# Attention stage: where the tensor engine issues the output-tile transpose relative to the probability transposes that share its PSUM bank

A Trainium2 kernel in raw Bass, reviewed for correctness before it was run.

## The reference

~~~python
import math
import jax, jax.numpy as jnp
from jax import lax
import numpy as np
D_MODEL = 1024
BATCH = 1
SEQ = 1024
DEPTH = 2
GRID_W = 64
CTX_LEN = 256
D_MIX = 2 * D_MODEL
SSD_HEADS = 16
SSD_HEAD_DIM = 64
SSD_WIDTH = SSD_HEADS * SSD_HEAD_DIM
SSD_GROUPS = 4
SSD_HPG = SSD_HEADS // SSD_GROUPS
SSD_STATE = 128
SSD_GN = SSD_GROUPS * SSD_STATE
SSD_XBC = SSD_WIDTH + 2 * SSD_GN
SSD_DT = 2 * SSD_HEADS
SSD_CHUNK = 128
SHORT_CONV = 3
DIFF_HEADS = 4
DIFF_DIM = 64
DIFF_WIDTH = DIFF_HEADS * 2 * DIFF_DIM
DIFF_SCALE = DIFF_DIM ** -0.5
Q_BLOCK = 128
ROPE_BASE = 10000.0
ROPE_FREQS = DIFF_DIM // 4
HY_WIDTH = D_MIX - SSD_WIDTH - DIFF_WIDTH
HY_ORDER = 2
HY_BANDS = 16
HY_EMB = 1 + 2 * HY_BANDS
HY_HIDDEN = 64
HY_DECAY_FAST = 0.3
HY_DECAY_SLOW = 1.5
HY_DECAY_TARGET = 1e-2
HY_MIN_DECAY = math.log(HY_DECAY_TARGET) / HY_DECAY_SLOW
HY_MAX_DECAY = math.log(HY_DECAY_TARGET) / HY_DECAY_FAST
IN_SIZES = (SSD_WIDTH, SSD_XBC, SSD_DT, DIFF_WIDTH, DIFF_WIDTH, DIFF_WIDTH, DIFF_WIDTH, 3 * HY_WIDTH, HY_WIDTH)
IN_SPLITS = tuple(int(s) for s in np.cumsum(IN_SIZES)[:-1])
N_IN = sum(IN_SIZES)
ALPHA = (2 * DEPTH) ** 0.25
BETA = (8 * DEPTH) ** -0.25
LN_EPS = 1e-5
RMS_EPS = 1e-6
F32 = jnp.float32
kernel_name = "hybrid_ssd_diffattn_hyena_dit"
def _layer_norm(x):
    xf = x.astype(F32)
    xc = xf - jnp.mean(xf, -1, keepdims=True)
    var = jnp.mean(xc * xc, -1, keepdims=True)
    return (xc * lax.rsqrt(var + LN_EPS)).astype(x.dtype)
def _rms_norm(x):
    xf = x.astype(F32)
    return (xf * lax.rsqrt(jnp.mean(xf * xf, -1, keepdims=True) + RMS_EPS)).astype(x.dtype)
def _centred_dwconv(u, w, b):
    pad = w.shape[0] // 2
    y = lax.conv_general_dilated(u, w[:, None, :].astype(u.dtype), (1,), [(pad, pad)],
                                 dimension_numbers=('NWC', 'WIO', 'NWC'),
                                 feature_group_count=u.shape[-1])
    return y + b
def _axial_rope_tables(L, dtype):
    rows = L // GRID_W
    row = jnp.repeat(jnp.arange(rows), GRID_W).astype(F32)
    col = jnp.tile(jnp.arange(GRID_W), rows).astype(F32)
    inv = ROPE_BASE ** (-jnp.arange(ROPE_FREQS, dtype=F32) / ROPE_FREQS)
    ar = row[:, None] * inv
    ac = col[:, None] * inv
    shp = (L, 1, 1, ROPE_FREQS)
    return (jnp.cos(ar).reshape(shp).astype(dtype), jnp.sin(ar).reshape(shp).astype(dtype),
            jnp.cos(ac).reshape(shp).astype(dtype), jnp.sin(ac).reshape(shp).astype(dtype))
def _rot_half(x, cos, sin):
    x1, x2 = jnp.split(x, 2, axis=-1)
    return jnp.concatenate([x1 * cos - x2 * sin, x2 * cos + x1 * sin], -1)
def _apply_axial_rope(x, rope):
    cr, sr, cc, sc = rope
    x_row, x_col = jnp.split(x, 2, axis=-1)
    return jnp.concatenate([_rot_half(x_row, cr, sr), _rot_half(x_col, cc, sc)], -1)
def _ssd_chunked(x, dt, a, bm, cm, h0):
    b, L, g, r, p = x.shape
    n = bm.shape[-1]
    q = SSD_CHUNK
    nc = L // q
    xc = x.reshape(b, nc, q, g, r, p)
    dtc = dt.reshape(b, nc, q, g, r).astype(F32)
    bc = bm.reshape(b, nc, q, g, n)
    cc = cm.reshape(b, nc, q, g, n)
    la = jnp.cumsum(dtc * a, axis=2)
    seg = la[:, :, :, None] - la[:, :, None, :]
    tri = jnp.tril(jnp.ones((q, q), bool))[:, :, None, None]
    decay = jnp.exp(jnp.where(tri, seg, -jnp.inf))
    cb = jnp.einsum('bclgn,bcsgn->bclsg', cc, bc).astype(F32)
    w = cb[..., None] * decay * dtc[:, :, None]
    y_diag = jnp.einsum('bclsgr,bcsgrp->bclgrp', w.astype(x.dtype), xc)
    to_end = jnp.exp(la[:, :, -1:] - la) * dtc
    states = jnp.einsum('bcsgn,bcsgr,bcsgrp->bcgrpn', bc, to_end.astype(x.dtype), xc)
    chunk_decay = jnp.exp(la[:, :, -1])
    def step(h, inp):
        dec, st = inp
        return h * dec[..., None, None] + st, h
    h_final, h_start = lax.scan(step, h0.astype(F32),
                                (jnp.moveaxis(chunk_decay, 1, 0), jnp.moveaxis(states, 1, 0).astype(F32)))
    h_start = jnp.moveaxis(h_start, 0, 1)
    y_off = jnp.einsum('bclgn,bcgrpn->bclgrp', cc, h_start.astype(x.dtype)) * jnp.exp(la)[..., None].astype(x.dtype)
    return (y_diag + y_off).reshape(b, L, g, r, p), h_final
def _ssd_prepare(xbc, dt_raw, conv_w, conv_b, dt_bias):
    B, L = xbc.shape[:2]
    xbc = jax.nn.silu(_centred_dwconv(xbc, conv_w, conv_b))
    xs, bm, cm = jnp.split(xbc, [SSD_WIDTH, SSD_WIDTH + SSD_GN], axis=-1)
    xs = xs.reshape(B, L, SSD_GROUPS, SSD_HPG, SSD_HEAD_DIM)
    bm = bm.reshape(B, L, SSD_GROUPS, SSD_STATE)
    cm = cm.reshape(B, L, SSD_GROUPS, SSD_STATE)
    dt = jax.nn.softplus(dt_raw.reshape(B, L, 2, SSD_HEADS).astype(F32) + dt_bias.astype(F32))
    dt = dt.reshape(B, L, 2, SSD_GROUPS, SSD_HPG)
    return xs, bm, cm, dt
def _ssd_bidir(lat, ctx, a_log, d_skip, need_ctx):
    xs, bm, cm, dt = lat
    xsc, bmc, cmc, dtc = ctx
    B = xs.shape[0]
    a = -jnp.exp(a_log.astype(F32)).reshape(2, SSD_GROUPS, SSD_HPG)
    h0 = jnp.zeros((B, SSD_GROUPS, SSD_HPG, SSD_HEAD_DIM, SSD_STATE), F32)
    flip = lambda t: jnp.flip(t, 1)
    yc_f, hc_f = _ssd_chunked(xsc, dtc[:, :, 0], a[0], bmc, cmc, h0)
    y_f, _ = _ssd_chunked(xs, dt[:, :, 0], a[0], bm, cm, hc_f)
    yc_b, hc_b = _ssd_chunked(flip(xsc), flip(dtc[:, :, 1]), a[1], flip(bmc), flip(cmc), h0)
    y_b, _ = _ssd_chunked(flip(xs), flip(dt[:, :, 1]), a[1], flip(bm), flip(cm), hc_b)
    dsk = d_skip.reshape(SSD_GROUPS, SSD_HPG, 1)
    y = y_f + flip(y_b) + dsk * xs
    yc = (yc_f + flip(yc_b) + dsk * xsc) if need_ctx else None
    return y, yc
def _diff_scores(q, k, v, lam):
    s = jnp.einsum('bqhmd,bkhmd->bhmqk', q, k).astype(F32) * DIFF_SCALE
    p = jax.nn.softmax(s, axis=-1)
    attn = p[:, :, 0] - lam * p[:, :, 1]
    return jnp.einsum('bhqk,bkhe->bqhe', attn.astype(v.dtype), v)
def _diff_attention(q, k, v, qc, kc, vc, lam_vecs, layer_idx, rope, need_ctx):
    B, L = q.shape[:2]
    Lc = qc.shape[1]
    shp = (DIFF_HEADS, 2, DIFF_DIM)
    q = _apply_axial_rope(q.reshape(B, L, *shp), rope)
    k = _apply_axial_rope(k.reshape(B, L, *shp), rope)
    v = v.reshape(B, L, DIFF_HEADS, 2 * DIFF_DIM)
    qc = qc.reshape(B, Lc, *shp)
    kc = kc.reshape(B, Lc, *shp)
    vc = vc.reshape(B, Lc, DIFF_HEADS, 2 * DIFF_DIM)
    lv = lam_vecs.astype(F32)
    lam_init = 0.8 - 0.6 * math.exp(-0.3 * layer_idx)
    lam = jnp.exp(jnp.sum(lv[0] * lv[1])) - jnp.exp(jnp.sum(lv[2] * lv[3])) + lam_init
    k_all = jnp.concatenate([kc, k], axis=1)
    v_all = jnp.concatenate([vc, v], axis=1)
    nb = L // Q_BLOCK
    q_blocks = jnp.moveaxis(q.reshape(B, nb, Q_BLOCK, *shp), 1, 0)
    o = lax.map(lambda qb: _diff_scores(qb, k_all, v_all, lam), q_blocks)
    o = jnp.moveaxis(o, 0, 1).reshape(B, L, DIFF_HEADS, 2 * DIFF_DIM)
    out = (_rms_norm(o) * (1.0 - lam_init)).reshape(B, L, DIFF_WIDTH)
    out_c = None
    if need_ctx:
        oc = _diff_scores(qc, kc, vc, lam)
        out_c = (_rms_norm(oc) * (1.0 - lam_init)).reshape(B, Lc, DIFF_WIDTH)
    return out, out_c
def _hyena_kernels_fft(L, filt):
    w1, b1, w2, b2, w3, b3, freq = [t.astype(F32) for t in filt]
    t = jnp.linspace(0.0, 1.0, L, dtype=F32)[:, None]
    wpos = (2.0 * math.pi / L) * jnp.arange(L, dtype=F32)[:, None]
    bands = jnp.linspace(1e-4, HY_BANDS - 1, HY_BANDS, dtype=F32)
    feats = jnp.concatenate([t, jnp.cos(wpos * bands), -jnp.sin(wpos * bands)], -1)
    hdn = jnp.sin(freq * (feats @ w1 + b1))
    hdn = jnp.sin(freq * (hdn @ w2 + b2))
    hf = (hdn @ w3 + b3).reshape(L, 2, HY_ORDER, HY_WIDTH)
    deltas = jnp.abs(jnp.linspace(HY_MIN_DECAY, HY_MAX_DECAY, HY_WIDTH, dtype=F32))
    hf = hf * jnp.exp(-t * deltas)[:, None, None, :]
    kern = jnp.concatenate([hf[:, 0], jnp.zeros((1, HY_ORDER, HY_WIDTH), F32), jnp.flip(hf[1:, 1], 0)], 0)
    kern = kern * lax.rsqrt(jnp.sum(kern * kern, 0, keepdims=True) + RMS_EPS)
    return jnp.fft.rfft(kern, axis=0)
def _fft_long_conv(u, kf, bias):
    L = u.shape[1]
    uf = jnp.fft.rfft(u.astype(F32), n=2 * L, axis=1)
    y = jnp.fft.irfft(uf * kf, n=2 * L, axis=1)[:, :L]
    return (y + bias.astype(F32) * u.astype(F32)).astype(u.dtype)
def _hyena(proj, conv_w, conv_b, filt, bias):
    L = proj.shape[1]
    v, x1, x2 = jnp.split(_centred_dwconv(proj, conv_w, conv_b), 3, axis=-1)
    kf = _hyena_kernels_fft(L, filt)
    z = x1 * _fft_long_conv(v, kf[:, 0], bias[0])
    return x2 * _fft_long_conv(z, kf[:, 1], bias[1])
def _trunk_layer(h, hc, mod, mod_c, w_in, ssd_conv_w, ssd_conv_b, dt_bias, a_log, d_skip, ssd_norm_w,
                 lam_vecs, hy_conv_w, hy_conv_b, hy_filt, hy_bias, w_out, ln_g, ln_b,
                 layer_idx, rope, need_ctx):
    B, L = h.shape[:2]
    Lc = hc.shape[1]
    shift, scale, gate = jnp.split(mod[:, None, :], 3, axis=-1)
    shift_c, scale_c, gate_c = jnp.split(mod_c, 3, axis=-1)
    u = _layer_norm(h) * (1.0 + scale) + shift
    uc = _layer_norm(hc) * (1.0 + scale_c) + shift_c
    z, xbc, dtr, q, k, v, gd, hp, gh = jnp.split(u @ w_in, IN_SPLITS, axis=-1)
    zc, xbcc, dtrc, qc, kc, vc, gdc, hpc, ghc = jnp.split(uc @ w_in, IN_SPLITS, axis=-1)
    ssd_lat = _ssd_prepare(xbc, dtr, ssd_conv_w, ssd_conv_b, dt_bias)
    ssd_ctx = _ssd_prepare(xbcc, dtrc, ssd_conv_w, ssd_conv_b, dt_bias)
    y_ssd, yc_ssd = _ssd_bidir(ssd_lat, ssd_ctx, a_log, d_skip, need_ctx)
    o_ssd = _rms_norm(y_ssd.reshape(B, L, SSD_WIDTH) * jax.nn.silu(z)) * ssd_norm_w
    o_diff, oc_diff = _diff_attention(q, k, v, qc, kc, vc, lam_vecs, layer_idx, rope, need_ctx)
    o_diff = o_diff * jax.nn.silu(gd)
    o_hy = _hyena(hp, hy_conv_w, hy_conv_b, hy_filt, hy_bias) * jax.nn.silu(gh)
    o = jnp.concatenate([o_ssd, o_diff, o_hy], axis=-1) @ w_out
    h_new = _layer_norm(ALPHA * h + gate * o) * ln_g + ln_b
    if not need_ctx:
        return h_new, None
    oc_ssd = _rms_norm(yc_ssd.reshape(B, Lc, SSD_WIDTH) * jax.nn.silu(zc)) * ssd_norm_w
    oc_diff = oc_diff * jax.nn.silu(gdc)
    oc_hy = _hyena(hpc, hy_conv_w, hy_conv_b, hy_filt, hy_bias) * jax.nn.silu(ghc)
    oc = jnp.concatenate([oc_ssd, oc_diff, oc_hy], axis=-1) @ w_out
    hc_new = _layer_norm(ALPHA * hc + gate_c * oc) * ln_g + ln_b
    return h_new, hc_new
def setup_inputs(seed: int = 0) -> dict:
    key = jax.random.key(seed)
    ks = jax.random.split(key, 32)
    nrm = lambda kk, shape, s: jax.random.normal(kk, shape, F32) * s
    dt0 = jnp.exp(jax.random.uniform(ks[9], (DEPTH, 2, SSD_HEADS), F32, math.log(1e-3), math.log(1e-1)))
    return {
        "x": nrm(ks[0], (BATCH, SEQ, D_MODEL), 1.0),
        "c": nrm(ks[1], (BATCH, D_MODEL), 1.0),
        "ctx": nrm(ks[2], (BATCH, CTX_LEN, D_MODEL), 1.0),
        "c_ctx": nrm(ks[3], (D_MODEL,), 1.0),
        "w_ada": nrm(ks[4], (DEPTH, D_MODEL, 3 * D_MODEL), 0.5 * D_MODEL ** -0.5),
        "b_ada": nrm(ks[5], (DEPTH, 3 * D_MODEL), 0.02),
        "w_in": nrm(ks[6], (DEPTH, D_MODEL, N_IN), D_MODEL ** -0.5),
        "ssd_conv_w": nrm(ks[7], (DEPTH, SHORT_CONV, SSD_XBC), SHORT_CONV ** -0.5),
        "ssd_conv_b": nrm(ks[8], (DEPTH, SSD_XBC), 0.02),
        "ssd_dt_bias": dt0 + jnp.log(-jnp.expm1(-dt0)),
        "ssd_a_log": jnp.log(jax.random.uniform(ks[10], (DEPTH, 2, SSD_HEADS), F32, 1.0, 16.0)),
        "ssd_d": 1.0 + nrm(ks[11], (DEPTH, SSD_HEADS), 0.1),
        "ssd_norm_w": 1.0 + nrm(ks[12], (DEPTH, SSD_WIDTH), 0.02),
        "diff_lambda": nrm(ks[13], (DEPTH, 4, DIFF_DIM), 0.1),
        "hy_conv_w": nrm(ks[14], (DEPTH, SHORT_CONV, 3 * HY_WIDTH), SHORT_CONV ** -0.5),
        "hy_conv_b": nrm(ks[15], (DEPTH, 3 * HY_WIDTH), 0.02),
        "hy_w1": nrm(ks[16], (DEPTH, HY_EMB, HY_HIDDEN), HY_EMB ** -0.5),
        "hy_b1": nrm(ks[17], (DEPTH, HY_HIDDEN), 0.1),
        "hy_w2": nrm(ks[18], (DEPTH, HY_HIDDEN, HY_HIDDEN), HY_HIDDEN ** -0.5),
        "hy_b2": nrm(ks[19], (DEPTH, HY_HIDDEN), 0.1),
        "hy_w3": nrm(ks[20], (DEPTH, HY_HIDDEN, 2 * HY_ORDER * HY_WIDTH), HY_HIDDEN ** -0.5),
        "hy_b3": nrm(ks[21], (DEPTH, 2 * HY_ORDER * HY_WIDTH), 0.02),
        "hy_freq": 1.0 + nrm(ks[22], (DEPTH, HY_HIDDEN), 0.1),
        "hy_bias": nrm(ks[23], (DEPTH, HY_ORDER, HY_WIDTH), 0.5),
        "w_out": nrm(ks[24], (DEPTH, D_MIX, D_MODEL), BETA * D_MIX ** -0.5),
        "ln_g": 1.0 + nrm(ks[25], (DEPTH, D_MODEL), 0.02),
        "ln_b": nrm(ks[26], (DEPTH, D_MODEL), 0.02),
    }
def reference(x, c, ctx, c_ctx, w_ada, b_ada, w_in, ssd_conv_w, ssd_conv_b, ssd_dt_bias, ssd_a_log, ssd_d,
              ssd_norm_w, diff_lambda, hy_conv_w, hy_conv_b, hy_w1, hy_b1, hy_w2, hy_b2, hy_w3, hy_b3,
              hy_freq, hy_bias, w_out, ln_g, ln_b):
    h, hc = x, ctx
    rope = _axial_rope_tables(x.shape[1], x.dtype)
    sc = jax.nn.silu(c)
    scc = jax.nn.silu(c_ctx)
    for l in range(DEPTH):
        mod = sc @ w_ada[l] + b_ada[l]
        mod_c = scc @ w_ada[l] + b_ada[l]
        hy_filt = (hy_w1[l], hy_b1[l], hy_w2[l], hy_b2[l], hy_w3[l], hy_b3[l], hy_freq[l])
        h, hc = _trunk_layer(h, hc, mod, mod_c, w_in[l], ssd_conv_w[l], ssd_conv_b[l], ssd_dt_bias[l],
                             ssd_a_log[l], ssd_d[l], ssd_norm_w[l], diff_lambda[l], hy_conv_w[l],
                             hy_conv_b[l], hy_filt, hy_bias[l], w_out[l], ln_g[l], ln_b[l],
                             l, rope, l < DEPTH - 1)
    return h
_drawn_inputs = setup_inputs
def setup_inputs(seed=0):
    import zlib
    import numpy as np
    out = dict(_drawn_inputs(seed))
    spreads = {}
    factors = {'ctx': 8.0,
     'c_ctx': 5.565,
     'ssd_conv_b': 8.0,
     'ssd_d': 8.0,
     'ssd_norm_w': 8.0,
     'diff_lambda': 8.0,
     'hy_conv_b': 2.674}
    for name, (base, spread) in spreads.items():
        noise = np.random.default_rng([zlib.crc32(name.encode()), seed]).standard_normal(out[name].shape)
        drawn = base * np.exp(spread * noise) if base else spread * noise
        out[name] = __import__('jax').numpy.asarray(drawn.astype(out[name].dtype))
    for name, factor in factors.items():
        out[name] = (out[name] * factor).astype(out[name].dtype)
    return out
~~~

## The kernel before

This version failed with a data race:

~~~text
PsumBankConflict: PSUM bank conflict (core 0): Activation READ(l0_at_pT) and the earlier PE WRITE(l0_at_pT) both use PSUM bank 6, partitions 0-31, and nothing orders them: the earlier instruction is PE instruction #4460 and engine Activation is only synchronized with PE instructions through #4459. Two engines may not access one 2048-byte PSUM bank within the same 32-partition quadrant at the same time, reads included and whether or not their bytes overlap (here partitions 0-127 on PE and 0-127 on Activation): the bank is one single-ported RAM per partition and the hardware does not arbitrate. On trn2 the NEFF runs to completion and NRT reports TRAINIUM_NC_ERROR_TYPE_PSUM_COLLISION (NRT_EXEC_COMPLETED_WITH_ERR, code 1004), a colliding read can return corrupted data and a colliding Activation or DVE write is mostly dropped; measured for every pairing of a PE write, an Activation read or write and a DVE read or write in one block, clean across quadrants and across banks. Order the two with a semaphore wait, or put them on different banks. (neuron-cc's scheduler fences such pairs, in a pass concourse does not run; Tile serializes the accesses to each PSUM bank.)
[cut]
~~~

Parts that the change does not touch are left out, as marked.

~~~python
import math
from contextlib import ExitStack, contextmanager
import numpy as np
import concourse.bass as bass
from concourse import mybir
F32 = mybir.dt.float32
F32R = mybir.dt.float32r
ACT = mybir.ActivationFunctionType
ALU = mybir.AluOpType
AX = mybir.AxisListType
P = 128
D = 1024
KD = D // P
LAT, CTX = 1024, 256
T = CTX + LAT
TT = T // P
CT = CTX // P
DEPTH = 2
GRID_W = 64
HEADS, HD = 16, 64
GROUPS, HPG, NS = 4, 4, 128
AH, AD = 4, 64
HYW = 512
ORDER = 2
BANDS, EMB, HID = 16, 33, 64
D_MIX = 2048
KM = D_MIX // P
SSD_TILES = HEADS * HD // P
SCALE = AD ** -0.5
ALPHA = (2 * DEPTH) ** 0.25
LN_EPS, RMS_EPS = 1e-5, 1e-6
BANK = 512
GW = 512
SIN_RANGE = 1.5 * 2.0 ** 23
# ... lines 35 to 107 left out
def stage(nc, *names):
    with ExitStack() as ctx:
        sems = [ctx.enter_context(nc.semaphore(n)) for n in names]
        yield ctx, sems
        nums = sorted(s.num for s in sems)
        starts = [n for n in nums if n - 1 not in nums]
        for first in starts:
            last = first
# ... lines 116 to 118 left out
def sb(nc, ctx, name, shape, dtype=F32):
    return ctx.enter_context(nc.sbuf_tensor(name, list(shape), dtype))
def ps(nc, ctx, name, cols):
    return ctx.enter_context(nc.psum_tensor(name, [P, cols], F32))
PASSES = ((0, 0), (1, 0), (0, 1))
def halves(lo, n):
    return [(c, min(BANK, n - c)) for c in range(lo, n, BANK)]
def norm_stage(nc, tag, u_hi, u_lo, ident, src_lat, src_ctx, c, c_ctx, w_ada, b_ada, mod_dram):
    NCH = 3 * D // GW
# ... lines 128 to 248 left out
def repeat(engine, times, body):
    if times == 1:
        body(0)
    else:
        with engine.Fori(0, times) as turn:
            body(turn)
def project_stage(nc, tag, u_hi, u_lo, w_in, runs, convs, swap, cos_d, sin_d):
    HW = GW // 2
    n_taps = sum(bias.shape[0] // P for _, bias in convs)
    with stage(nc, tag + "w0_in", tag + "w1_in", tag + "tables_in", tag + "w_rounded", tag + "w_split", tag + "pad_ready", tag + "acc_ready", tag + "acc_free",
# ... lines 259 to 275 left out
        STG_LAT = CTX + 2
# ... lines 277 to 424 left out
def v_dt_stage(nc, tag, u_hi, u_lo, w_in, tri, ident, dt_bias, a_log, v_d, la_d, small):
    la, dt, to_end, whole = (small[:, i] for i in range(4))
    H2 = 2 * HEADS
    with stage(nc, tag + "wv_in", tag + "wdt_in", tag + "wdt_split", tag + "wv_rounded", tag + "wv_split", tag + "vec_in", tag + "v_mm", tag + "v_copied", tag + "v_out", tag + "dt_mm",
# ... lines 429 to 444 left out
        N = TT * H2
# ... lines 446 to 475 left out
                                           start=(k == n == 0), stop=(k == KD - 1 and n == 2))
                    mm.then_inc(v_mm, 1)
                pe.wait_ge(dve_step, 7)
                da = tmp[:, 3].rearrange("p (t h) -> p t h", h=H2)
                pe.matmul(lam[:, :, 0:HEADS], tri[:, 0], da[:, :, 0:HEADS], start=True, stop=True)
                pe.matmul(lam[:, :, HEADS:H2], tri[:, 1], da[:, :, HEADS:H2], start=True, stop=True)
                pe.matmul(pl[:, BANK:BANK + N], tri[:, 2], tmp[:, 3], start=True, stop=True).then_inc(la_mm, 1)
                pe.wait_ge(la_ready, 1)
                for t in range(TT):
                    mm = pe.transpose(pt[0:H2, t * P:(t + 1) * P], la[:, t], ident[:, :])
                mm.then_inc(laT_mm, 1)
            @block.gpsimd
            def _(pool):
                pool.wait_ge(wv_in, 16)
                for k in range(0, KD):
                    pool.tensor_copy(wv_s[0][:, k], wv[:, k]).then_inc(wv_rounded, 1)
                    pool.wait_ge(wv_rounded, k + 1)
                    pool.tensor_tensor(wv_s[1][:, k], wv[:, k], wv_s[0][:, k], ALU.subtract).then_inc(wv_split, 1)
            @block.scalar
            def _(act):
                act.wait_ge(vec_in, 32)
                act.activation(alog[:], alog[:], ACT.Exp).then_inc(act_step, 1)
                act.wait_ge(dve_step, 2)
                act.activation(tmp[:, 1], tmp[:, 1], ACT.Exp, scale=-1.0).then_inc(act_step, 1)
                act.wait_ge(act_step, 2)
                act.activation(tmp[:, 1], tmp[:, 1], ACT.Ln, bias=1.0).then_inc(act_step, 1)
                for t in range(TT):
                    act.wait_ge(v_mm, t + 1)
                    act.activation(vb[:, t], pv[:, (t % 2) * BANK:(t % 2 + 1) * BANK], ACT.Copy).then_inc(v_copied, 1)
                    act.wait_ge(v_copied, t + 1)
                    act.dma_start(v_d[t * P:(t + 1) * P], vb[:, t]).then_inc(v_out, 16)
                act.wait_ge(dve_step, 8)
                act.activation(to_end.rearrange(flat), to_end.rearrange(flat), ACT.Exp).then_inc(act_step, 1)
                act.activation(whole.rearrange(flat), pl[:, BANK:BANK + N], ACT.Exp).then_inc(act_step, 1)
                act.wait_ge(v_out, 16 * TT)
            @block.vector
            def _(dve):
                def bc(v):
                    return v[:].unsqueeze(1).to_broadcast([P, TT, H2])
                x3 = tmp[:, 0].rearrange("p (t h) -> p t h", h=H2)
                dve.wait_ge(wdt_in, 16)
                dve.tensor_copy(wdt_s[0][:], wdt[:]).then_inc(wdt_split, 1)
                dve.wait_ge(wdt_split, 1)
                dve.tensor_tensor(wdt_s[1][:], wdt[:], wdt_s[0][:], ALU.subtract).then_inc(wdt_split, 1)
                dve.wait_ge(dt_mm, 1)
                dve.wait_ge(vec_in, 32)
                dve.tensor_tensor(x3, pd[:, 0:N].rearrange("p (t h) -> p t h", h=H2), bc(bias), ALU.add).then_inc(dve_step, 1)
                dve.wait_ge(dve_step, 1)
                dve.scalar_tensor_tensor(tmp[:, 1], tmp[:, 0], -1.0, tmp[:, 0], ALU.mult, ALU.max).then_inc(dve_step, 1)
                dve.tensor_scalar(tmp[:, 2], tmp[:, 0], 0.0, None, ALU.max).then_inc(dve_step, 1)
                dve.wait_ge(act_step, 3)
                dve.wait_ge(dve_step, 3)
                dve.tensor_tensor(dt.rearrange(flat), tmp[:, 1], tmp[:, 2], ALU.add).then_inc(dve_step, 1)
                dve.wait_ge(dve_step, 4)
                dve.tensor_tensor(x3, dt, bc(alog), ALU.mult).then_inc(dve_step, 1)
                dve.wait_ge(dve_step, 5)
                dve.tensor_scalar(tmp[:, 3], tmp[:, 0], -1.0, None, ALU.mult).then_inc(dve_step, 2)
                dve.wait_ge(la_mm, 1)
                dve.tensor_copy(la, lam).then_inc(la_ready, 1)
                dve.wait_ge(la_ready, 1)
                dve.tensor_tensor(to_end, end, la, ALU.subtract).then_inc(dve_step, 1)
                dve.wait_ge(laT_mm, 1)
                dve.tensor_copy(laT[:], pt[0:H2, 0:T]).then_inc(laT_ready, 1)
                dve.wait_ge(act_step, 5)
                dve.tensor_tensor(to_end.rearrange(flat), to_end.rearrange(flat), dt.rearrange(flat), ALU.mult).then_inc(dve_step, 1)
def attention_stage(nc, tag, layer, first_tile, ident, tri, lam_vecs, qk_d, v_d, gate_d, o_d):
    tiles = list(range(first_tile, TT))
    nq = len(tiles)
    t0 = first_tile * P
    units = [(h, q) for h in range(AH) for q in tiles]
    NU = len(units)
    def keys(q):
        return CTX if q < CT else T
    batches = [-(-keys(q) // BANK) for _, q in units]
    before = [sum(batches[:n]) for n in range(NU + 1)]
    with stage(nc, tag + "lam_in", tag + "s00_in", tag + "s01_in", tag + "s10_in", tag + "s11_in", tag + "v0_in", tag + "v1_in",
               tag + "lam_step", tag + "lam_exp", tag + "scored", tag + "maxed", tag + "exped", tag + "mix_step", tag + "mixed", tag + "turned",
               tag + "turned_copied", tag + "pv_done", tag + "squared", tag + "log_done", tag + "rms_ready", tag + "scaled", tag + "o_turned",
               tag + "gated", tag + "stored0", tag + "stored1") as (ctx, sems):
        (lam_in, s00_in, s01_in, s10_in, s11_in, v0_in, v1_in, lam_step, lam_exp, scored, maxed, exped, mix_step, mixed, turned, turned_copied,
         pv_done, squared, log_done, rms_ready, scaled, o_turned, gated, stored0, stored1) = sems
        stored = (stored0, stored1)
        score_in = ((s00_in, s01_in), (s10_in, s11_in))
        value_in = (v0_in, v1_in)
        q_s = sb(nc, ctx, tag + "q", [P, 2, 2, T], F32R)
        k_hi = sb(nc, ctx, tag + "k_hi", [P, 2, 2, T], F32R)
        k_lo = sb(nc, ctx, tag + "k_lo", [P, 2, 2, T], F32R)
        g_s = sb(nc, ctx, tag + "g", [P, 2, T])
        v_s = sb(nc, ctx, tag + "v", [P, 2, TT, P])
        o_s = sb(nc, ctx, tag + "o", [P, 2, T])
        prob = sb(nc, ctx, tag + "prob", [P, 2, 2, T])
        mix = sb(nc, ctx, tag + "mix", [P, 2, T])
        mixT = sb(nc, ctx, tag + "mixT", [P, TT, P])
        junk = sb(nc, ctx, tag + "junk", [P, P])
        o_t = sb(nc, ctx, tag + "o_t", [P, 2, P])
        nmax = sb(nc, ctx, tag + "nmax", [P, 2, 2])
        sums = sb(nc, ctx, tag + "sums", [P, 2, 2])
        recip = sb(nc, ctx, tag + "recip", [P, 4, 2])
        back = sb(nc, ctx, tag + "back", [P, 2])
        ss = sb(nc, ctx, tag + "ss", [P, 2])
        rms = sb(nc, ctx, tag + "rms", [P, 2, 2])
        lv = sb(nc, ctx, tag + "lv", [P, 4, AD])
        lt = sb(nc, ctx, tag + "lt", [P, 2, AD])
        lam = sb(nc, ctx, tag + "lam", [P, 4])
        cst = sb(nc, ctx, tag + "cst", [P, 2])
        pS = ps(nc, ctx, tag + "pS", 6 * BANK)
        pT = ps(nc, ctx, tag + "pT", BANK)
        pO = ps(nc, ctx, tag + "pO", BANK)
        with nc.Block() as block:
            @block.sync
            def _(sp):
                sp.dma_start(lv[:], lam_vecs.partition_broadcast(P)).then_inc(lam_in, 16)
                def load(h):
                    s, row = h % 2, P * h
                    if h >= 2:
                        sp.wait_ge(gated, (h - 1) * nq)
                    for m in range(2):
                        lo = row + AD * m
                        for part in range(2):
                            at = slice(AD * part, AD * (part + 1))
                            sp.dma_start(q_s[at, s, m, t0:].bitcast(F32), qk_d[part, lo:lo + AD, t0:]).then_inc(score_in[s][m], 16)
                            sp.dma_start(k_hi[at, s, m].bitcast(F32), qk_d[0, HYW + lo:HYW + lo + AD]).then_inc(score_in[s][m], 16)
                            sp.dma_start(k_lo[at, s, m].bitcast(F32), qk_d[1, HYW + lo:HYW + lo + AD]).then_inc(score_in[s][m], 16)
                    sp.dma_start(v_s[:, s], v_d.rearrange("(t p) n -> p t n", p=P)[:, :, row:row + P]).then_inc(value_in[s], 16)
                    sp.dma_start(g_s[:, s, t0:], gate_d[row:row + P, t0:]).then_inc(value_in[s], 16)
                def store(h):
                    sp.wait_ge(gated, (h + 1) * nq)
                    sp.dma_start(o_d[1024 + h * P:1024 + (h + 1) * P, t0:], o_s[:, h % 2, t0:]).then_inc(stored[h % 2], 16)
                load(0)
                load(1)
                for h in range(AH):
                    store(h)
                    if h + 2 < AH:
                        load(h + 2)
                for s in range(2):
                    sp.wait_ge(stored[s], 16 * (AH // 2))
            @block.tensor
            def _(pe):
                def scores(n, m):
                    h, q = units[n]
                    s = h % 2
                    if q == tiles[0]:
                        pe.wait_ge(score_in[s][m], 96 * (h // 2 + 1))
                    if n:
                        pe.wait_ge(exped, 2 * (n - 1) + m + 1)
                    for c, w in halves(0, keys(q)):
                        out = pS[:, m * 3 * BANK + c:m * 3 * BANK + c + w]
                        pe.matmul(out, q_s[:, s, m, q * P:(q + 1) * P], k_hi[:, s, m, c:c + w], start=True, stop=False)
                        mm = pe.matmul(out, q_s[:, s, m, q * P:(q + 1) * P], k_lo[:, s, m, c:c + w], start=False, stop=True)
                    mm.then_inc(scored, 1)
                def turn(n, b):
                    h, q = units[n]
                    if b == 0:
                        pe.wait_ge(mixed, n + 1)
                    if n or b:
                        pe.wait_ge(turned_copied, before[n] + b)
                    if b == 0 and n >= 3:
                        pe.wait_ge(gated, n - 2)
                    for kt in range(4 * b, min(4 * b + 4, keys(q) // P)):
                        mm = pe.transpose(pT[:, (kt % 4) * P:(kt % 4 + 1) * P], mix[:, n % 2, kt * P:(kt + 1) * P], ident[:, :])
                    mm.then_inc(turned, 1)
                def turn_out(n, alone):
                    pe.wait_ge(scaled, n + 1)
                    if alone:
                        pe.wait_ge(turned_copied, before[NU])
                        if n:
                            pe.wait_ge(gated, n)
                    pe.transpose(pT[:, 2 * P:3 * P], o_t[:, n % 2], ident[:, :]).then_inc(o_turned, 1)
                def values(n):
                    h, q = units[n]
                    if q == tiles[0]:
                        pe.wait_ge(value_in[h % 2], 32 * (h // 2 + 1))
                    if n:
                        pe.wait_ge(scaled, n)
                    for kt in range(keys(q) // P):
                        if kt % 4 == 0:
                            pe.wait_ge(turned_copied, before[n] + kt // 4 + 1)
                        mm = pe.matmul(pO[:, 0:P], mixT[:, kt], v_s[:, h % 2, kt], start=(kt == 0), stop=(kt == keys(q) // P - 1))
                    mm.then_inc(pv_done, 1)
                for i in range(NU + 4):
                    turning = batches[i - 2] if 2 <= i < NU + 2 else 0
                    if turning > 1:
                        turn(i - 2, 0)
                    if i < NU:
                        scores(i, 0)
                    if turning > 2:
                        turn(i - 2, 1)
                    if i < NU:
                        scores(i, 1)
                    if turning:
                        turn(i - 2, turning - 1)
                    if 4 <= i:
                        turn_out(i - 4, not turning)
                    if turning:
                        values(i - 2)
            @block.scalar
            def _(act):
                act.preload_act_table_set("natural_log_exp_and_others")
                act.wait_ge(lam_step, 3)
                act.activation(lam[:, 2:4], lam[:, 0:2], ACT.Exp).then_inc(lam_exp, 1)
                def exp(n, m):
                    h, q = units[n]
                    act.wait_ge(maxed, 2 * n + m + 1)
                    if n >= 2:
                        act.wait_ge(mixed, n - 1)
                    act.activation(prob[:, n % 2, m, 0:keys(q)], pS[:, m * 3 * BANK:m * 3 * BANK + keys(q)], ACT.Exp,
                                   bias=nmax[:, n % 2, m:m + 1], accum_out=sums[:, n % 2, m:m + 1]).then_inc(exped, 1)
                def copy(n, b):
                    h, q = units[n]
                    act.wait_ge(turned, before[n] + b + 1)
                    w = min(BANK, keys(q) - b * BANK)
                    act.activation(mixT[:, 4 * b:4 * b + w // P].rearrange("p a b -> p (a b)"), pT[:, 0:w], ACT.Copy).then_inc(turned_copied, 1)
                def norm(n):
                    act.wait_ge(pv_done, n + 1)
                    act.activation(junk[:], pO[:, 0:P], ACT.Square, scale=recip[:, n % 4, 0:1], accum_out=ss[:, n % 2:n % 2 + 1]).then_inc(squared, 1)
                    act.wait_ge(squared, n + 1)
                    act.activation(rms[:, n % 2, 0:1], ss[:, n % 2:n % 2 + 1], ACT.Ln, scale=1.0 / P, bias=cst[:, 0:1]).then_inc(log_done, 1)
                    act.wait_ge(log_done, n + 1)
                    act.activation(rms[:, n % 2, 1:2], rms[:, n % 2, 0:1], ACT.Exp, scale=-0.5, bias=cst[:, 1:2]).then_inc(rms_ready, 1)
                for i in range(NU + 3):
                    turning = batches[i - 2] if 2 <= i < NU + 2 else 0
                    if turning > 1:
                        copy(i - 2, 0)
                    if i >= 3:
                        norm(i - 3)
                    if turning > 2:
                        copy(i - 2, 1)
                    if i < NU:
                        exp(i, 0)
                    if turning:
                        copy(i - 2, turning - 1)
                    if i < NU:
                        exp(i, 1)
            @block.vector
            def _(dve):
                dve.memset(cst[:, 0:1], RMS_EPS)
                dve.memset(cst[:, 1:2], math.log(1.0 - lam_init(layer))).then_inc(lam_step, 1)
                dve.wait_ge(lam_in, 16)
                dve.tensor_tensor(lt[:], lv[:, 0:4:2], lv[:, 1:4:2], ALU.mult).then_inc(lam_step, 1)
                dve.wait_ge(lam_step, 2)
                dve.tensor_reduce(lam[:, 0:2], lt[:], AX.X, ALU.add).then_inc(lam_step, 1)
                dve.wait_ge(lam_exp, 1)
                dve.tensor_tensor(lam[:, 1:2], lam[:, 3:4], lam[:, 2:3], ALU.subtract).then_inc(lam_step, 1)
                dve.wait_ge(lam_step, 4)
                dve.tensor_scalar(lam[:, 0:1], lam[:, 1:2], -lam_init(layer), None, ALU.add).then_inc(lam_step, 1)
                dve.wait_ge(lam_step, 5)
                def maximum(n, m):
                    h, q = units[n]
                    dve.wait_ge(scored, 2 * n + m + 1)
                    dve.tensor_reduce(nmax[:, n % 2, m:m + 1], pS[:, m * 3 * BANK:m * 3 * BANK + keys(q)], AX.X, ALU.max, negate=True).then_inc(maxed, 1)
                def combine(n):
                    h, q = units[n]
                    s = n % 2
                    dve.wait_ge(exped, 2 * n + 2)
                    dve.reciprocal(recip[:, n % 4], sums[:, s]).then_inc(mix_step, 1)
                    dve.wait_ge(mix_step, 2 * n + 1)
                    dve.tensor_scalar(back[:, s:s + 1], recip[:, n % 4, 1:2], sums[:, s, 0:1], lam[:, 0:1], ALU.mult, ALU.mult).then_inc(mix_step, 1)
                    dve.wait_ge(mix_step, 2 * n + 2)
                    if n >= 2:
                        dve.wait_ge(turned, before[n - 1])
                    dve.scalar_tensor_tensor(mix[:, s, 0:keys(q)], prob[:, s, 1, 0:keys(q)], back[:, s:s + 1], prob[:, s, 0, 0:keys(q)], ALU.mult, ALU.add).then_inc(mixed, 1)
                def scale(n):
                    dve.wait_ge(rms_ready, n + 1)
                    if n >= 2:
                        dve.wait_ge(o_turned, n - 1)
                    dve.tensor_scalar(o_t[:, n % 2], pO[:, 0:P], recip[:, n % 4, 0:1], rms[:, n % 2, 1:2], ALU.mult, ALU.mult).then_inc(scaled, 1)
                def gate(n):
                    h, q = units[n]
                    dve.wait_ge(o_turned, n + 1)
                    dve.wait_ge(turned_copied, before[min(n + 2, NU - 1) + 1])
                    if q == tiles[0] and h >= 2:
                        dve.wait_ge(stored[h % 2], 16 * (h // 2))
                    dve.tensor_tensor(o_s[:, h % 2, q * P:(q + 1) * P], pT[:, 2 * P:3 * P], g_s[:, h % 2, q * P:(q + 1) * P], ALU.mult).then_inc(gated, 1)
                for i in range(NU + 4):
                    if i < NU:
                        maximum(i, 0)
                    if 1 <= i < NU + 1:
                        combine(i - 1)
                    if 3 <= i < NU + 3:
                        scale(i - 3)
                    if i < NU:
                        maximum(i, 1)
                    if i >= 4:
                        gate(i - 4)
def ssd_stage(nc, tag, first_tile, tri, ident, small, skip, xbc_d, la_d, gate_z, o_d):
    XG = HPG * HD
    XT = XG // P
    BODY = 2
    outs = list(range(first_tile, TT))
    NO = len(outs)
    order = [list(range(TT)), list(range(CT))[::-1] + list(range(CT, TT))[::-1]]
    NSTEP = TT - 1
    with stage(nc, tag + "in0", tag + "in1", tag + "z0_in", tag + "z1_in", tag + "la0_in", tag + "la1_in", tag + "skip_in", tag + "zeroed", tag + "picked", tag + "turned", tag + "x_copied",
               tag + "end_scaled", tag + "dt_scaled", tag + "state_mm", tag + "decayed", tag + "state_ready", tag + "cb_mm", tag + "cb_masked", tag + "seg_ready",
               tag + "dec_ready", tag + "w_ready", tag + "c_scaled", tag + "y_mm", tag + "skipped", tag + "gated", tag + "stored0", tag + "stored1") as (ctx, sems):
        (in0, in1, z0_in, z1_in, la0_in, la1_in, skip_in, zeroed, picked, turned, x_copied, end_scaled, dt_scaled, state_mm, decayed, state_ready, cb_mm, cb_masked, seg_ready,
         dec_ready, w_ready, c_scaled, y_mm, skipped, gated, stored0, stored1) = sems
        group_in, z_in, la_in, stored = (in0, in1), (z0_in, z1_in), (la0_in, la1_in), (stored0, stored1)
        xT = sb(nc, ctx, tag + "xT", [P, BODY, XT, T])
        zT = sb(nc, ctx, tag + "zT", [P, BODY, XT, T])
        bT = sb(nc, ctx, tag + "bT", [P, BODY, T])
        cT = sb(nc, ctx, tag + "cT", [P, BODY, T])
        o_s = sb(nc, ctx, tag + "o", [P, BODY, XT, T])
        tok = sb(nc, ctx, tag + "tok", [P, TT, XG + P])
        xdt = sb(nc, ctx, tag + "xdt", [P, TT, 2, HPG, HD])
        xend = sb(nc, ctx, tag + "xend", [P, TT, 2, HPG, HD])
        state = sb(nc, ctx, tag + "state", [P, 2, TT, HPG, HD])
        fade = sb(nc, ctx, tag + "fade", [P, 2, HPG, HD])
        mine = sb(nc, ctx, tag + "mine", [P, BODY, 4, TT, 2, HPG])
        la_b = sb(nc, ctx, tag + "la_b", [P, 2, 2, HPG, P])
        seg = sb(nc, ctx, tag + "seg", [P, 2, 2, HPG, P])
        cs = sb(nc, ctx, tag + "cs", [P, 2, 2 * HPG, P])
        cbm = sb(nc, ctx, tag + "cbm", [P, 2, 2, P])
        d_s = sb(nc, ctx, tag + "d", [P, SSD_TILES])
        part = sb(nc, ctx, tag + "part", [P, XT, P])
        pT = ps(nc, ctx, tag + "pT", 2 * BANK)
        pS = ps(nc, ctx, tag + "pS", 2 * BANK)
        pC = ps(nc, ctx, tag + "pC", 2 * BANK)
        pY = ps(nc, ctx, tag + "pY", 2 * BANK)
        steps = [(d, order[d][n], order[d][n + 1]) for n in range(NSTEP) for d in range(2)]
        needed = list(dict.fromkeys(c for _, c, _ in steps))
        def turns(engine, body):
            with engine.Fori(0, GROUPS // BODY) as turn:
                def groups():
                    for hh in range(BODY):
                        body(hh, BODY * turn + hh, turn)
                groups()
        with nc.Block() as block:
            @block.sync
            def _(sp):
                for half in range(2):
                    with nc.allow_non_contiguous_dma(reason="one value per head"):
                        sp.dma_start(d_s[HD * half:HD * (half + 1), :], skip.rearrange("(n b) -> b n", b=2)[half].partition_broadcast(HD)).then_inc(skip_in, 16)
                def load_group(gr):
                    hh = gr % BODY
                    if gr >= BODY:
                        sp.wait_ge(stored[hh], 16 * (gr // BODY))
                    t0 = first_tile * P
                    sp.dma_start(xT[:, hh], xbc_d[gr * XG:(gr + 1) * XG].rearrange("(n p) t -> p n t", p=P)).then_inc(group_in[hh], 16)
                    sp.dma_start(bT[:, hh], xbc_d[1024 + gr * P:1024 + (gr + 1) * P]).then_inc(group_in[hh], 16)
                    sp.dma_start(cT[:, hh], xbc_d[1536 + gr * P:1536 + (gr + 1) * P]).then_inc(group_in[hh], 16)
                    sp.dma_start(zT[:, hh, :, t0:], gate_z[gr * XG:(gr + 1) * XG, t0:].rearrange("(n p) t -> p n t", p=P)).then_inc(z_in[hh], 16)
                def store_group(gr):
                    hh, t0 = gr % BODY, first_tile * P
                    sp.wait_ge(gated, NO * (gr + 1) + 2)
                    sp.dma_start(o_d[gr * XG:(gr + 1) * XG, t0:].rearrange("(n p) t -> p n t", p=P), o_s[:, hh, :, t0:]).then_inc(stored[hh], 16)
                load_group(0)
# ... lines 823 to 839 left out
            def _(pe):
                pe.wait_ge(zeroed, 1)
                def body(hh, gr, turn):
                    pe.wait_ge(group_in[hh], 48 * (turn + 1))
                    for p, c in enumerate(needed):
                        pe.wait_ge(x_copied, TT * gr + p + 1)
# ... lines 846 to 855 left out
                    def outputs(i):
# ... lines 857 to 861 left out
                        pe.wait_ge(c_scaled, NO * gr + i + 1)
                        pe.wait_ge(gated, NO * gr + i + 1)
                        for j in range(HPG):
                            out = pY[HD * (j % 2):HD * (j % 2 + 1), b + (j // 2) * P:b + (j // 2 + 1) * P]
                            for d in range(2):
                                pe.matmul(out, xdt[:, c, d, j], seg[:, i % 2, d, j], start=(d == 0), stop=False)
                                mm = pe.matmul(out, state[:, d, c, j], cs[:, i % 2, d * HPG + j], start=False, stop=(d == 1))
                        mm.then_inc(y_mm, 1)
                    for i in range(NO + 1):
# ... lines 871 to 879 left out
            def _(act):
                act.preload_act_table_set("natural_log_exp_and_others")
                act.sem_inc(x_copied, 2)
                def body(hh, gr, turn):
                    for p, c in enumerate(needed):
                        act.wait_ge(turned, TT * gr + p + 1)
# ... lines 886 to 892 left out
            def _(pool):
                def body(hh, gr, turn):
                    pool.wait_ge(picked, gr + 1)
                    def scale(dst, kind, c):
# ... lines 897 to 911 left out
            def _(dve):
# ... lines 913 to 916 left out
                dve.sem_inc(cb_masked, 2)
                dve.sem_inc(gated, 2)
                dve.wait_ge(skip_in, 32)
                def body(hh, gr, turn):
                    cols = small[:].rearrange("p k t (d h) -> p (k t) d h", d=2)[:, :, :, bass.ds(HPG * gr, HPG)]
                    dve.tensor_copy(mine[:, hh].rearrange("p k t d h -> p (k t) d h"), cols).then_inc(picked, 1)
# ... lines 923 to 947 left out
                    def gate(i):
                        at, c = NO * gr + i, outs[i]
                        cols, b = slice(c * P, (c + 1) * P), (i % 2) * BANK
                        dve.wait_ge(y_mm, at + 3)
                        dve.wait_ge(gated, at + 2)
                        if i == 0:
                            dve.wait_ge(z_in[hh], 16 * (turn + 1))
                        for n in range(XT):
                            last = dve.scalar_tensor_tensor(part[:, n], xT[:, hh, n, cols], d_s[:, bass.ds(XT * gr + n, 1)], pY[:, b + n * P:b + (n + 1) * P], ALU.mult, ALU.add)
                        last.then_inc(skipped, 1)
                        dve.wait_ge(skipped, at + 1)
                        dve.tensor_tensor(o_s[:, hh, :, cols], part[:], zT[:, hh, :, cols], ALU.mult).then_inc(gated, 1)
                    for i in range(NO + 2):
                        if 1 <= i < NO + 1:
# ... lines 962 to 1101 left out
def filter_stage(nc, tag, J, tri, feat_d, decay_d, fwd_d, w1_d, b1_d, w2_d, b2_d, w3_d, b3_d, freq_d, bias_d, kf_d):
    n = J * P
    with stage(nc, tag + "mlp_in", tag + "w3_in", tag + "mat_in", tag + "bias_in", tag + "dec0_in", tag + "dec1_in", tag + "mlp_mm", tag + "mlp_step", tag + "sin_done",
# ... lines 1105 to 1123 left out
        R = sb(nc, ctx, tag + "R", [P, J, 2, HYW])
# ... lines 1125 to 1127 left out
        K = sb(nc, ctx, tag + "K", [P, 2 * J + 1, HYW])
# ... lines 1129 to 1133 left out
        with nc.Block() as block:
# ... lines 1135 to 1154 left out
            def _(pe):
# ... lines 1156 to 1166 left out
                for o in range(ORDER):
# ... lines 1168 to 1177 left out
                    for e in range(2):
# ... lines 1179 to 1181 left out
                        for k in range(J):
# ... lines 1183 to 1186 left out
                            if e and k == 0:
                                pe.matmul(out, mats[:, 4 * J], R[:, 0, 0], start=True, stop=False)
                                pe.matmul(out, mats[:, 4 * J + 1], keep[:], start=False, stop=False)
                            else:
                                pe.matmul(out, mats[:, 4 * k + 2 * e], R[:, k, 0], start=True, stop=False)
                            pe.matmul(out, mats[:, 4 * k + 2 * e + 1], R[:, k, 1], start=False, stop=True).then_inc(k_mm, 1)
            @block.scalar
            def _(act):
# ... lines 1195 to 1301 left out
def hyena_stage(nc, tag, J, tok0, ident, hp_d, gate_d, kf_d, fwd_d, inv_d, o_d):
    n = J * P
    CTS = HYW // P
    with stage(nc, tag + "v_in", tag + "x1_in", tag + "x2_in", tag + "g_in", tag + "mats_in", tag + "k0_in", tag + "k1_in", tag + "turned", tag + "tok_ready",
# ... lines 1306 to 1314 left out
        R = sb(nc, ctx, tag + "R", [P, J, 2, HYW])
        Tm = sb(nc, ctx, tag + "Tm", [P, 16, HYW])
        K = sb(nc, ctx, tag + "K", [P, 2 * J + 1, HYW])
# ... lines 1318 to 1324 left out
        with nc.Block() as block:
# ... lines 1326 to 1342 left out
            def _(pe):
# ... lines 1344 to 1356 left out
                def forward(i):
# ... lines 1358 to 1364 left out
                    for part in range(2):
                        out = pX[:, b + part * BANK:b + part * BANK + HYW]
                        pe.matmul(out, fwd[:, 4 * k + 2 * part], R[:, k, 0], start=True, stop=False)
                        mm = pe.matmul(out, fwd[:, 4 * k + 2 * part + 1], R[:, k, 1], start=False, stop=True)
                    mm.then_inc(x_mm, 1)
                def backward(i):
# ... lines 1371 to 1375 left out
                    for part in range(2):
                        at = b + part * BANK
                        m1, m2 = inv[:, 4 * k + 2 * part], inv[:, 4 * k + 2 * part + 1]
                        if o == 0:
                            pe.matmul(pQ[:, at:at + HYW], m1, R[:, k, 0], start=True, stop=False)
                            mm = pe.matmul(pQ[:, at:at + HYW], m2, R[:, k, 1], start=False, stop=True)
                        else:
                            for ct in range(CTS):
                                out = pQ[:, at + ct * P:at + (ct + 1) * P]
                                pe.matmul(out, R[:, k, 0, ct * P:(ct + 1) * P], m1, start=True, stop=False)
                                mm = pe.matmul(out, R[:, k, 1, ct * P:(ct + 1) * P], m2, start=False, stop=True)
                    mm.then_inc(q_mm, 1)
                for o in range(ORDER):
# ... lines 1389 to 1446 left out
def output_stage(nc, tag, first_tile, tri, o_d, w_out, norm_w, mod_d, ln_g, ln_b, h_lat, h_ctx, dst_lat, dst_ctx):
    tiles = list(range(first_tile, TT))
    NT = len(tiles)
    with stage(nc, tag + "w0_in", tag + "w1_in", tag + "w2_in", tag + "nw_in", tag + "vec_in", tag + "o_in", tag + "h_in", tag + "w_rounded", tag + "w_split", tag + "o_rounded", tag + "o_split", tag + "squared",
# ... lines 1451 to 1456 left out
        WS = len(w_in)
# ... lines 1458 to 1615 left out
def hybrid_backbone(nc, a, out):
    def dram(name, shape):
        return nc.dram_tensor(name, list(shape), F32, kind="Internal").ap()
# ... lines 1619 to 1629 left out
    KF = {J: dram("kf%d_d" % J, [ORDER, P, 2 * J + 1, HYW]) for J in (CT, LAT // P)}
    with ExitStack() as ctx:
# ... lines 1632 to 1643 left out
        for layer in range(DEPTH):
# ... lines 1645 to 1661 left out
            for J, name, tok0, cols in ((LAT // P, "lat", CTX, slice(CTX, T)), (CT, "ctx", 0, slice(0, CTX))):
                if J == CT and not need_ctx:
                    continue
                first = tok0 // P
# ... lines 1666 to 1672 left out
INPUTS = ["x", "c", "ctx", "c_ctx", "w_ada", "b_ada", "w_in", "ssd_conv_w", "ssd_conv_b", "ssd_dt_bias", "ssd_a_log", "ssd_d",
          "ssd_norm_w", "diff_lambda", "hy_conv_w", "hy_conv_b", "hy_w1", "hy_b1", "hy_w2", "hy_b2", "hy_w3", "hy_b3",
          "hy_freq", "hy_bias", "w_out", "ln_g", "ln_b"]
def kernel(**inputs):
    import concourse.bacc as bacc
    from concourse.bass_utils import run_bass_kernel_spmd
    nc = bacc.Bacc("TRN2", target_bir_lowering=False, num_devices=1)
    arrays = {name: np.ascontiguousarray(inputs[name]) for name in INPUTS}
    arrays.update(constants())
    a = {name: nc.dram_tensor(name, list(v.shape), mybir.dt.from_np(v.dtype), kind="ExternalInput").ap() for name, v in arrays.items()}
    out = nc.dram_tensor("out", [1, LAT, D], F32, kind="ExternalOutput").ap()
# ... lines 1684 to 1687 left out
~~~

## The change

The attention stage keeps one PSUM bank, `pT`, for two jobs: transposing the mixed probabilities in batches of up to four 128-column blocks, and transposing the normalised output tile into columns 2P to 3P. The change issues the output transpose inside `turn`, ahead of the last probability batch of a unit, so that one `turned` increment covers both writes before ScalarE reads the bank. In the drain iterations, where no probabilities remain, the tensor engine waits for the last copy and the previous gate, then transposes the output alone.

~~~diff
--- before.py
+++ after.py
@@ -622,25 +622,23 @@
                         out = pS[:, m * 3 * BANK + c:m * 3 * BANK + c + w]
                         pe.matmul(out, q_s[:, s, m, q * P:(q + 1) * P], k_hi[:, s, m, c:c + w], start=True, stop=False)
                         mm = pe.matmul(out, q_s[:, s, m, q * P:(q + 1) * P], k_lo[:, s, m, c:c + w], start=False, stop=True)
                     mm.then_inc(scored, 1)
-                def turn(n, b):
+                def turn(n, b, with_out):
                     h, q = units[n]
                     if b == 0:
                         pe.wait_ge(mixed, n + 1)
                     if n or b:
                         pe.wait_ge(turned_copied, before[n] + b)
                     if b == 0 and n >= 3:
                         pe.wait_ge(gated, n - 2)
+                    if with_out:
+                        turn_out(n - 2)
                     for kt in range(4 * b, min(4 * b + 4, keys(q) // P)):
                         mm = pe.transpose(pT[:, (kt % 4) * P:(kt % 4 + 1) * P], mix[:, n % 2, kt * P:(kt + 1) * P], ident[:, :])
                     mm.then_inc(turned, 1)
-                def turn_out(n, alone):
+                def turn_out(n):
                     pe.wait_ge(scaled, n + 1)
-                    if alone:
-                        pe.wait_ge(turned_copied, before[NU])
-                        if n:
-                            pe.wait_ge(gated, n)
                     pe.transpose(pT[:, 2 * P:3 * P], o_t[:, n % 2], ident[:, :]).then_inc(o_turned, 1)
                 def values(n):
                     h, q = units[n]
                     if q == tiles[0]:
@@ -654,21 +652,22 @@
                     mm.then_inc(pv_done, 1)
                 for i in range(NU + 4):
                     turning = batches[i - 2] if 2 <= i < NU + 2 else 0
                     if turning > 1:
-                        turn(i - 2, 0)
+                        turn(i - 2, 0, False)
                     if i < NU:
                         scores(i, 0)
                     if turning > 2:
-                        turn(i - 2, 1)
+                        turn(i - 2, 1, False)
                     if i < NU:
                         scores(i, 1)
                     if turning:
-                        turn(i - 2, turning - 1)
-                    if 4 <= i:
-                        turn_out(i - 4, not turning)
-                    if turning:
+                        turn(i - 2, turning - 1, i >= 4)
                         values(i - 2)
+                    elif i >= 4:
+                        pe.wait_ge(turned_copied, before[NU])
+                        pe.wait_ge(gated, i - 4)
+                        turn_out(i - 4)
             @block.scalar
             def _(act):
                 act.preload_act_table_set("natural_log_exp_and_others")
                 act.wait_ge(lam_step, 3)
~~~

## The check

The check is the build for the chip, then a run in the instruction-level simulator with its race detector on. The run must end, and the outputs must be finite and agree with the reference within bounds. The ways it can end:

A. it passes
B. a data race: two accesses to the same memory (SBUF, PSUM or DRAM) that nothing orders, a PSUM bank conflict among them
C. a semaphore race: a wait that different increments can meet, or an increment or clear that is not ordered with a wait and can change what the wait sees
D. deadlock or hang: instructions wait on each other for ever, whether the build finds the cycle, the simulator stops, or the run times out
E. NaN or inf turns up in an output or on the way
F. wrong values: finite, but they differ from the reference by more than the check allows
G. a read of memory that was never written or still holds another tile's data, or an access out of bounds
H. the build refuses the kernel: no space, an operand or instruction that the hardware rules do not allow, or a check of the builder such as low-precision accumulation
I. the chip stops the program with an error

## The review, before the run

**`pT`, bank 6, PE against ScalarE.** This is the place of the old failure: the output transpose followed `turned`, so it could overlap `copy`. Now `turn_out(n - 2)` precedes the block transposes, and `mm.then_inc(turned, 1)` sits on the last of them. `copy` waits `turned >= before[n] + b + 1`, so the output write is behind it. Before the output write, `pe.wait_ge(turned_copied, before[n] + b)` has retired the previous copy. With `before[2] = 2`, unit 2 at b=2 waits for 4, which is `copy(2, 1)`.

**Columns.** 1280 keys give batches of 512, 512 and 256. The last batch holds kt 8 and 9, in columns 0 to 2P. A context unit has 256 keys and also uses only those columns. The output at `2 * P:3 * P` is therefore not overwritten. Later transposes may clear written bits in the bank but not data, as the Trainium skill's PSUM page states, and nothing accumulates in this bank.

**`pT`, VectorE.** `gate(n)` waits `o_turned >= n + 1` and `turned_copied >= before[n + 3]`. That is the last copy of unit n+2, the unit whose turn carried output n. The copy itself waited on `turned`, so VectorE is ordered after the block transposes through ScalarE. The next PE write is `turn(n + 3, 0)`, which waits `gated >= n + 1`, exactly gate n. The guard `n >= 3` suffices, since the first output is carried by unit 2. For a single-batch unit such as unit 10, the `gated` wait stands above `turn_out` in the same call.

**Drain.** In layer 0, NU is 40. At i=41 `turn(39, 2, True)` carries output 37, and gate 37 brings `gated` to 38. At i=42 PE waits `turned_copied >= before[40]` and `gated >= 38`, then writes output 38. At i=43 it waits for 39 and writes output 39. Every output is transposed once, 40 `o_turned` increments in all. Layer 1 has 32 units of three batches and the same pattern. The dropped `if n` guard is harmless, because i-4 is at least 30 there.

**Deadlock.** The `scaled` wait now precedes the last `turned`. In PE iteration i it needs `scale(i - 4)`, which VectorE runs in iteration i-1. That needs `norm(i - 4)`, which ScalarE also runs in i-1. The norm needs `values(i - 4)`, from PE iteration i-2. `turn(i - 2, 0)` needs `gate(i - 5)`, the end of VectorE iteration i-1, whose copies and output transpose also belong to i-1. `values(i - 2)` needs `scale(i - 3)` and the last copy, neither of which needs a later PE instruction. No cycle.

**Other buffers, checked.**
- `pO`: `values(n)` waits `scaled >= n`; scale follows norm through `rms_ready`. Safe.
- `pS`: max after `scored`, exp after `maxed`, next scores after `exped`. Safe.
- `mix`: slot reuse waits `turned >= before[n - 1]`. Safe.
- `mixT`: the copy follows a turn that PE issues after the previous `values`. Safe.
- `o_t`: `scale` waits `o_turned >= n - 1`. Safe.
- `recip`: four slots; unit n+4 overwrites in VectorE iteration n+5 behind its `exped` wait, and that exp waited on a `maxed` which VectorE raised in n+4, after scale n in n+3. Safe.
- `sums` and `prob` wait on `mixed`. `nmax` is ordered through `exped` and `scored`. Safe.
- `o_s`: two slots, store waits on full heads, and head h+2 waits `stored`. Safe.
- PSUM space: 6 + 1 + 1 banks. Safe.

**Semaphores.** `turned`, `o_turned`, `turned_copied`, `gated` and `scaled` each have one incrementing engine, and counts match the waits.

**Numerics.** The arithmetic is unchanged; only the order of independent transposes moved. The calls `turn(…, False)` and `turn(…, i >= 4)` match the new signature.

**Least trust.** The old run stopped inside layer 0 attention. Gating, the drain and any stage that runs later were not shown to be clean by it, and large parts of the SSD, Hyena and output stages are not visible here. The SSD output ring that is visible counts correctly: two initial `gated` credits match two `pY` banks.

Chances: A 0.76, B 0.09, C 0.02, D 0.03, E 0.01, F 0.06, G 0.01, H 0.01, I 0.01.

Forecast: A.

## The result

The version passed the check. It also gave the right result on a Trainium2 chip.

## Why

**The old conflict on `pT`.** In the version before, PE ended a unit's turning with `mm.then_inc(turned, 1)` and then issued `turn_out(i - 4, not turning)`. ScalarE's `copy` waits only for `turned`, so it could read the bank while PE wrote columns 2P to 3P. The tool message fits: a ScalarE read of `l0_at_pT`, synchronised with PE through #4459, met a PE write of `l0_at_pT` at #4460. After the other `turned` increments PE goes on to `scores`, which writes `pS`, to `values`, which writes `pO`, or, in the trips with no scores left, to the next `turn`, which waits for `turned_copied` first. Disjoint columns give no protection, because the rule covers a bank and quadrant, whichever bytes are touched.

**What orders the two now.** `turn_out(n - 2)` stands before the loop of block transposes, and the `turned` increment is on the last of them. PE writes PSUM in issue order, so the copy's wait covers the output write as well. The previous copy is retired first by `pe.wait_ge(turned_copied, before[n] + b)`, which stands above the call. Moving the call above that wait, or back below the increment, would let PE and ScalarE meet in the bank again.

**Why the output survives.** The last batch of every unit is 256 columns wide. With 1280 keys the batches are 512, 512 and 256, and a context unit has one batch of 256. The blocks that follow the output fill columns 0 to 2P only. Carrying the output in the call `turn(i - 2, 0, False)` instead of in the last batch would let a full batch of four blocks overwrite 2P to 3P, which points to wrong values (not run).

**VectorE on the same bank.** `gate(n)` waits for `o_turned` at n + 1 and for `turned_copied` at `before[min(n + 2, NU - 1) + 1]`. Away from the tail that is the last copy of unit n+2, the unit whose turn carries output n. So `gate` also stands behind the block transposes and ScalarE's read of them. PE's next write is `turn(n + 3, 0)`, which waits `gated` at n + 1. Output n+1 comes later still, so `gate(n)` has read the columns first.

**The drain.** With 40 units in layer 0, i=42 waits for all copies and 38 gates before output 38. Trip i=43 waits for 39 gates before output 39. Without `pe.wait_ge(gated, i - 4)`, PE could write output 39 while VectorE still read output 38 (not run).

**No cycle.** The `scaled` wait moved ahead of the last `turned` of its unit. In PE trip i it needs `scale(i - 4)`, which stands in VectorE's trip i-1. That rests on `norm(i - 4)` in ScalarE's trip i-1, which needs `values(i - 4)` from PE's trip i-2. All of these stand earlier than the waiter, and the run ended.

**What the evidence settles.** The message before and the pass after decide that the moved transpose removed the reported conflict, and that the later stages pass the check too. They do not show which of the other waits is strictly needed, since no run leaves one out. They also say nothing of speed: PE may now hold back a unit's last transposes while it waits for `scaled` (not timed).

## On a chip

The race detector asks whether anything orders two accesses, while on the chip, by the Trainium skill's PSUM page, colliding reads can return wrong data near the edge of the overlap even without an error. A simulator pass alone therefore leaves it to the chip to confirm that the modelled ordering holds there. Here the run on the chip also gave the right result, so nothing shown points to a difference.

## The review in hindsight

The review was right. The deciding step was "Now `turn_out(n - 2)` precedes the block transposes, and `mm.then_inc(turned, 1)` sits on the last of them", joined to the check that the last batch "holds kt 8 and 9, in columns 0 to 2P" and that a context unit "also uses only those columns". The first closes the reported conflict. The second closes the new risk that the reordering creates, since transposes now follow the output into the same bank before it is read.

The review also followed the moved `scaled` wait through VectorE, ScalarE and PE by trip number, which ruled out a new deadlock, and it counted the last two drain trips.

Its remaining doubt lay where the old run had not reached, such as gating, the drain and later stages. That was a fair place for it, and the pass settled it.

## What to carry to other kernels

When two jobs share a PSUM bank, check that the semaphore the reader waits for is raised after every write to that bank that is not itself held back until the read is done, including writes to columns the reader does not touch. If a write is moved ahead of the increment, check at least three more things: that later writes before the read miss its columns, that the earlier readers of the bank are retired above it, and that any wait which moved with it depends only on earlier work. Count the tail trips separately, because there the usual carrier of the write may be gone, and then its waits must be given explicitly.
